# Start-up loading of the parameter table: the first norm gain gets its own early path, and the other vectors move to the Pool queue and are transposed after the first product

A Trainium2 kernel in raw Bass, reviewed for correctness before it was run.

## The reference

~~~python
import jax, jax.numpy as jnp
from jax import lax
import numpy as np
D_MODEL = 2048
BATCH = 1
SEQ = 256
DEPTH = 1
CHUNK = 64
N_MEM = 256
RMS_EPS = 1e-6
RW_HEADS = 16
RW_HEAD_DIM = 64
RW_WIDTH = RW_HEADS * RW_HEAD_DIM
RW_DECAY_LORA = 64
RW_AAA_LORA = 64
RW_GATE_LORA = 160
RW_GN_EPS = 64e-5
RW_COLS = 3 * RW_WIDTH + RW_DECAY_LORA + RW_AAA_LORA + RW_GATE_LORA
GDN_QK_HEADS = 4
GDN_V_HEADS = 8
GDN_HEAD_DIM = 128
GDN_QK_WIDTH = GDN_QK_HEADS * GDN_HEAD_DIM
GDN_V_WIDTH = GDN_V_HEADS * GDN_HEAD_DIM
GDN_CONV = 4
GDN_CONV_CH = 2 * GDN_QK_WIDTH + GDN_V_WIDTH
GDN_COLS = GDN_CONV_CH + GDN_V_WIDTH + 2 * GDN_V_HEADS
N_BRANCH = 2
BRANCH_WIDTH = 1024
GATE_COLS = N_BRANCH * D_MODEL
IN_COLS = RW_COLS + GDN_COLS + GATE_COLS
MEM_HEADS = 4
MEM_HEAD_DIM = D_MODEL // MEM_HEADS
D_FF = 5632
kernel_name = "rwkv7_gdn_macaron_hybrid"
def _split(t, sizes):
    return jnp.split(t, [int(s) for s in np.cumsum(sizes)[:-1]], axis=-1)
def _rmsnorm(x, g, eps=RMS_EPS):
    xf = x.astype(jnp.float32)
    y = xf * lax.rsqrt(jnp.mean(xf * xf, axis=-1, keepdims=True) + eps)
    return (y * g.astype(jnp.float32)).astype(x.dtype)
def _l2norm(x, eps=1e-6):
    xf = x.astype(jnp.float32)
    return xf * lax.rsqrt(jnp.sum(xf * xf, axis=-1, keepdims=True) + eps)
def _swiglu_ffn(x, norm_g, w_gate, w_up, w_down):
    h = _rmsnorm(x, norm_g)
    return (jax.nn.silu(h @ w_gate) * (h @ w_up)) @ w_down
def _token_shift(x):
    return jnp.pad(x, ((0, 0), (1, 0), (0, 0)))[:, :-1]
def _causal_depthwise_conv(x, w):
    K, C = w.shape
    return lax.conv_general_dilated(
        x, w[:, None, :], window_strides=(1,), padding=[(K - 1, 0)],
        dimension_numbers=("NWC", "WIO", "NWC"), feature_group_count=C)
def _rwkv7_recurrence(r, w, k, v, a, b):
    B_, T, H, N = r.shape
    def step(S, inp):
        r_t, w_t, k_t, v_t, a_t, b_t = inp
        sa = jnp.einsum("bhij,bhj->bhi", S, a_t)
        S = S * w_t[:, :, None, :] + sa[..., None] * b_t[:, :, None, :] + v_t[..., None] * k_t[:, :, None, :]
        return S, jnp.einsum("bhij,bhj->bhi", S, r_t)
    xs = tuple(jnp.moveaxis(t, 1, 0) for t in (r, w, k, v, a, b))
    _, y = lax.scan(step, jnp.zeros((B_, H, N, N), jnp.float32), xs)
    return jnp.moveaxis(y, 0, 1)
def _rwkv7_branch(cols, shift_mu, w0, w2, a0, a2, g2, k_k, k_a, r_k, ln_w, ln_b):
    B_, T, _ = cols.shape
    cols = cols + (_token_shift(cols) - cols) * shift_mu
    r, k, v, wl, al, gl = _split(cols, (RW_WIDTH, RW_WIDTH, RW_WIDTH, RW_DECAY_LORA, RW_AAA_LORA, RW_GATE_LORA))
    w_log = -jax.nn.softplus(-(w0 + jnp.tanh(wl) @ w2)) - 0.5
    a = jax.nn.sigmoid(a0 + al @ a2)
    g = jax.nn.sigmoid(gl) @ g2
    def heads(t):
        return t.reshape(B_, T, RW_HEADS, RW_HEAD_DIM).astype(jnp.float32)
    kk = _l2norm(heads(k * k_k))
    k = k * (1 + (a - 1) * k_a)
    r_h, k_h, v_h, a_h = heads(r), heads(k), heads(v), heads(a)
    decay = jnp.exp(-jnp.exp(heads(w_log)))
    y = _rwkv7_recurrence(r_h, decay, k_h, v_h, -kk, kk * a_h)
    mu = jnp.mean(y, axis=-1, keepdims=True)
    var = jnp.mean(jnp.square(y - mu), axis=-1, keepdims=True)
    y = ((y - mu) * lax.rsqrt(var + RW_GN_EPS)).reshape(B_, T, RW_WIDTH)
    y = y * ln_w.astype(jnp.float32) + ln_b.astype(jnp.float32)
    bonus = jnp.sum(r_h * k_h * r_k.astype(jnp.float32), axis=-1, keepdims=True) * v_h
    y = y + bonus.reshape(B_, T, RW_WIDTH)
    return (y * g.astype(jnp.float32)).astype(cols.dtype)
def _chunked_gated_delta_rule(q, k, v, g, beta):
    B_, T, H, Dk = q.shape
    Dv = v.shape[-1]
    nc = T // CHUNK
    def to_chunks(t):
        return t.reshape((B_, nc, CHUNK, H) + t.shape[3:]).swapaxes(2, 3)
    q, k, v, g, beta = map(to_chunks, (q, k, v, g, beta))
    gc = jnp.cumsum(g, axis=-1)
    idx = jnp.arange(CHUNK)
    lower = idx[:, None] >= idx[None, :]
    strict = idx[:, None] > idx[None, :]
    diff = gc[..., :, None] - gc[..., None, :]
    decay = jnp.where(lower, jnp.exp(jnp.where(lower, diff, 0.0)), 0.0)
    k_beta = k * beta[..., None]
    v_beta = v * beta[..., None]
    m = jnp.where(strict, jnp.einsum("bnhid,bnhjd->bnhij", k_beta, k) * decay, 0.0)
    tri = m + jnp.eye(CHUNK, dtype=m.dtype)
    u = lax.linalg.triangular_solve(tri, v_beta, left_side=True, lower=True, unit_diagonal=True)
    w = lax.linalg.triangular_solve(tri, k_beta * jnp.exp(gc)[..., None], left_side=True, lower=True, unit_diagonal=True)
    a_qk = jnp.where(lower, jnp.einsum("bnhid,bnhjd->bnhij", q, k) * decay, 0.0)
    def step(S, inp):
        q_c, k_c, u_c, w_c, a_c, gc_c = inp
        v_new = u_c - jnp.einsum("bhld,bhde->bhle", w_c, S)
        o = (jnp.einsum("bhld,bhde->bhle", q_c * jnp.exp(gc_c)[..., None], S)
             + jnp.einsum("bhij,bhje->bhie", a_c, v_new))
        g_last = gc_c[..., -1]
        S = (S * jnp.exp(g_last)[..., None, None]
             + jnp.einsum("bhld,bhle->bhde", k_c * jnp.exp(g_last[..., None] - gc_c)[..., None], v_new))
        return S, o
    xs = tuple(jnp.moveaxis(t, 1, 0) for t in (q, k, u, w, a_qk, gc))
    _, o = lax.scan(step, jnp.zeros((B_, H, Dk, Dv), jnp.float32), xs)
    return o.transpose(1, 0, 3, 2, 4).reshape(B_, T, H, Dv)
def _gdn_branch(cols, conv_w, a_log, dt_bias, norm_w):
    B_, T, _ = cols.shape
    qkv, z, b_raw, a_raw = _split(cols, (GDN_CONV_CH, GDN_V_WIDTH, GDN_V_HEADS, GDN_V_HEADS))
    qkv = jax.nn.silu(_causal_depthwise_conv(qkv.astype(jnp.float32), conv_w.astype(jnp.float32)))
    q, k, v = _split(qkv, (GDN_QK_WIDTH, GDN_QK_WIDTH, GDN_V_WIDTH))
    rep = GDN_V_HEADS // GDN_QK_HEADS
    q = jnp.repeat(_l2norm(q.reshape(B_, T, GDN_QK_HEADS, GDN_HEAD_DIM)), rep, axis=2) * (GDN_HEAD_DIM ** -0.5)
    k = jnp.repeat(_l2norm(k.reshape(B_, T, GDN_QK_HEADS, GDN_HEAD_DIM)), rep, axis=2)
    v = v.reshape(B_, T, GDN_V_HEADS, GDN_HEAD_DIM)
    beta = jax.nn.sigmoid(b_raw.astype(jnp.float32))
    g = -jnp.exp(a_log.astype(jnp.float32)) * jax.nn.softplus(a_raw.astype(jnp.float32) + dt_bias.astype(jnp.float32))
    o = _chunked_gated_delta_rule(q, k, v, g, beta)
    z = z.reshape(B_, T, GDN_V_HEADS, GDN_HEAD_DIM).astype(jnp.float32)
    o = o * lax.rsqrt(jnp.mean(o * o, axis=-1, keepdims=True) + RMS_EPS) * norm_w.astype(jnp.float32) * jax.nn.silu(z)
    return o.reshape(B_, T, GDN_V_WIDTH).astype(cols.dtype)
def _memory_cross_attention(h, mem, q_norm, kv_norm, w_mq, w_mk, w_mv, w_mo):
    B_, T, _ = h.shape
    hq = _rmsnorm(h, q_norm)
    mkv = _rmsnorm(mem, kv_norm)
    q = (hq @ w_mq).reshape(B_, T, MEM_HEADS, MEM_HEAD_DIM)
    k = (mkv @ w_mk).reshape(B_, -1, MEM_HEADS, MEM_HEAD_DIM)
    v = (mkv @ w_mv).reshape(B_, -1, MEM_HEADS, MEM_HEAD_DIM)
    s = jnp.einsum("bthd,bmhd->bhtm", q, k).astype(jnp.float32) * (MEM_HEAD_DIM ** -0.5)
    p = jax.nn.softmax(s, axis=-1).astype(v.dtype)
    o = jnp.einsum("bhtm,bmhd->bthd", p, v).reshape(B_, T, D_MODEL)
    return o @ w_mo
def setup_inputs(seed: int = 0) -> dict:
    key = jax.random.key(seed)
    ks = iter(jax.random.split(key, 48))
    L = DEPTH
    def nrm(shape, scale):
        return jax.random.normal(next(ks), shape, jnp.float32) * scale
    def gain(shape):
        return 1.0 + nrm(shape, 0.02)
    def unif(shape, lo, hi):
        return jax.random.uniform(next(ks), shape, jnp.float32, lo, hi)
    dt = jnp.exp(unif((L, GDN_V_HEADS), float(np.log(1e-3)), float(np.log(1e-1))))
    return {
        "x": nrm((BATCH, SEQ, D_MODEL), 1.0),
        "mem": nrm((BATCH, N_MEM, D_MODEL), 1.0),
        "ffn1_norm": gain((L, D_MODEL)),
        "ffn1_w_gate": nrm((L, D_MODEL, D_FF), D_MODEL ** -0.5),
        "ffn1_w_up": nrm((L, D_MODEL, D_FF), D_MODEL ** -0.5),
        "ffn1_w_down": nrm((L, D_FF, D_MODEL), D_FF ** -0.5),
        "mix_norm": gain((L, D_MODEL)),
        "w_in": nrm((L, D_MODEL, IN_COLS), D_MODEL ** -0.5),
        "rw_shift_mu": unif((L, RW_COLS), 0.0, 1.0),
        "rw_w0": unif((L, RW_WIDTH), -6.0, -1.0),
        "rw_w2": nrm((L, RW_DECAY_LORA, RW_WIDTH), 0.1 * RW_DECAY_LORA ** -0.5),
        "rw_a0": nrm((L, RW_WIDTH), 0.1),
        "rw_a2": nrm((L, RW_AAA_LORA, RW_WIDTH), 0.1 * RW_AAA_LORA ** -0.5),
        "rw_g2": nrm((L, RW_GATE_LORA, RW_WIDTH), RW_GATE_LORA ** -0.5),
        "rw_k_k": 0.85 + nrm((L, RW_WIDTH), 0.02),
        "rw_k_a": 1.0 + nrm((L, RW_WIDTH), 0.02),
        "rw_r_k": nrm((L, RW_HEADS, RW_HEAD_DIM), 0.1),
        "rw_ln_w": gain((L, RW_WIDTH)),
        "rw_ln_b": nrm((L, RW_WIDTH), 0.01),
        "gdn_conv_w": nrm((L, GDN_CONV, GDN_CONV_CH), GDN_CONV ** -0.5),
        "gdn_a_log": jnp.log(unif((L, GDN_V_HEADS), 1.0, 16.0)),
        "gdn_dt_bias": dt + jnp.log(-jnp.expm1(-dt)),
        "gdn_norm_w": gain((L, GDN_HEAD_DIM)),
        "w_lift": nrm((L, N_BRANCH, BRANCH_WIDTH, D_MODEL), BRANCH_WIDTH ** -0.5),
        "w_out": nrm((L, D_MODEL, D_MODEL), D_MODEL ** -0.5),
        "mem_q_norm": gain((L, D_MODEL)),
        "mem_kv_norm": gain((L, D_MODEL)),
        "w_mq": nrm((L, D_MODEL, D_MODEL), D_MODEL ** -0.5),
        "w_mk": nrm((L, D_MODEL, D_MODEL), D_MODEL ** -0.5),
        "w_mv": nrm((L, D_MODEL, D_MODEL), D_MODEL ** -0.5),
        "w_mo": nrm((L, D_MODEL, D_MODEL), D_MODEL ** -0.5),
        "ffn2_norm": gain((L, D_MODEL)),
        "ffn2_w_gate": nrm((L, D_MODEL, D_FF), D_MODEL ** -0.5),
        "ffn2_w_up": nrm((L, D_MODEL, D_FF), D_MODEL ** -0.5),
        "ffn2_w_down": nrm((L, D_FF, D_MODEL), D_FF ** -0.5),
        "final_norm": gain((D_MODEL,)),
    }
def reference(x, mem, ffn1_norm, ffn1_w_gate, ffn1_w_up, ffn1_w_down,
              mix_norm, w_in, rw_shift_mu, rw_w0, rw_w2, rw_a0, rw_a2, rw_g2,
              rw_k_k, rw_k_a, rw_r_k, rw_ln_w, rw_ln_b,
              gdn_conv_w, gdn_a_log, gdn_dt_bias, gdn_norm_w,
              w_lift, w_out,
              mem_q_norm, mem_kv_norm, w_mq, w_mk, w_mv, w_mo,
              ffn2_norm, ffn2_w_gate, ffn2_w_up, ffn2_w_down, final_norm):
    B_, T, _ = x.shape
    h = x
    for l in range(DEPTH):
        h = h + 0.5 * _swiglu_ffn(h, ffn1_norm[l], ffn1_w_gate[l], ffn1_w_up[l], ffn1_w_down[l])
        u = _rmsnorm(h, mix_norm[l])
        proj = u @ w_in[l]
        rw_cols, gdn_cols, gate_cols = _split(proj, (RW_COLS, GDN_COLS, GATE_COLS))
        y_rw = _rwkv7_branch(rw_cols, rw_shift_mu[l], rw_w0[l], rw_w2[l], rw_a0[l], rw_a2[l], rw_g2[l],
                             rw_k_k[l], rw_k_a[l], rw_r_k[l], rw_ln_w[l], rw_ln_b[l])
        y_gdn = _gdn_branch(gdn_cols, gdn_conv_w[l], gdn_a_log[l], gdn_dt_bias[l], gdn_norm_w[l])
        gates = jax.nn.sigmoid(gate_cols.reshape(B_, T, N_BRANCH, D_MODEL))
        merged = (gates[:, :, 0] * (y_rw @ w_lift[l, 0])
                  + gates[:, :, 1] * (y_gdn @ w_lift[l, 1]))
        h = h + merged @ w_out[l]
        h = h + _memory_cross_attention(h, mem, mem_q_norm[l], mem_kv_norm[l], w_mq[l], w_mk[l], w_mv[l], w_mo[l])
        h = h + 0.5 * _swiglu_ffn(h, ffn2_norm[l], ffn2_w_gate[l], ffn2_w_up[l], ffn2_w_down[l])
    return _rmsnorm(h, final_norm)
_drawn_inputs = setup_inputs
def setup_inputs(seed=0):
    import zlib
    import numpy as np
    out = dict(_drawn_inputs(seed))
    spreads = {}
    factors = {'ffn1_norm': 6.025,
     'mix_norm': 3.916,
     'rw_w2': 42.349,
     'rw_a0': 4.67,
     'rw_a2': 4.778,
     'rw_k_k': 200.0,
     'rw_k_a': 8.0,
     'rw_ln_w': 200.0,
     'rw_ln_b': 200.0,
     'gdn_norm_w': 36.435,
     'mem_q_norm': 8.0,
     'mem_kv_norm': 23.552,
     'ffn2_norm': 34.488,
     'final_norm': 24.489}
    for name, (base, spread) in spreads.items():
        noise = np.random.default_rng([zlib.crc32(name.encode()), seed]).standard_normal(out[name].shape)
        drawn = base * np.exp(spread * noise) if base else spread * noise
        out[name] = __import__('jax').numpy.asarray(drawn.astype(out[name].dtype))
    for name, factor in factors.items():
        out[name] = (out[name] * factor).astype(out[name].dtype)
    return out
~~~

## The kernel before

This version passed the check below.

Parts that the change does not touch are left out, as marked.

~~~python
from contextlib import ExitStack
import concourse.bass as bass
from concourse import mybir
F32 = mybir.dt.float32
F32R = mybir.dt.float32r
ALU = mybir.AluOpType
ACT = mybir.ActivationFunctionType
AX_X = mybir.AxisListType.X
ds = bass.ds
P = 128
T = 256
TT = T // P
D = 2048
KT = D // P
F = 5632
FT = F // P
CW = 512
SK = 2
RING = 4
NFC = F // CW
NDC = D // CW
RMS_EPS = 1e-6
C = 64
NCH = T // C
RW = 1024
RH = 64
RW_GN_EPS = 64e-5
LORA_D, LORA_A, LORA_G = 64, 64, 160
LORA = LORA_D + LORA_A + LORA_G
RW_COLS = 3 * RW + LORA
GH = 128
GHV = 8
GQ = 512
GV = 1024
CONV = 4
# ... lines 36 to 39 left out
AUXW = LORA + 2 * GHV
MH = 4
MHD = D // MH
MHK = MHD // P
HALVES = 2
EXP_HALF = 0.6065306597126334
PRM_LIST = [("ffn1_norm", KT), ("mix_norm", KT), ("mem_q_norm", KT), ("mem_kv_norm", KT), ("ffn2_norm", KT),
# ... lines 47 to 49 left out
PRM = {}
# ... lines 51 to 57 left out
NPRM = _at
STEPS = {
# ... lines 60 to 78 left out
SLOTS_ACT = {
# ... lines 80 to 93 left out
SLOTS_DVE = {
# ... lines 95 to 163 left out
def build(nc, A):
    prods, turns, nats = plan()
    with ExitStack() as ctx:
        sems = {}
        def sem(name):
            if name not in sems:
                sems[name] = ctx.enter_context(nc.semaphore(name))
            return sems[name]
        base = -(-nc.sbuf_base // 64) * 64
        ctx.enter_context(nc.sbuf_tensor("slab", [P, 207 * 256], F32))
        def at(name, kib, shape, dt=F32):
            return nc.alloc_sbuf_tensor_at(name, [P] + shape, dt, offset=int(base + kib * 1024))
        h = at("h", 0, [TT, D])
        raw = at("raw", 16, [RING, SK, CW])
# ... lines 178 to 180 left out
        xlo = at("xlo", 80, [KT, T], F32R)
        ident = at("ident", 96, [P])
        ones = at("ones", 96.5, [P])
        headones = at("headones", 97, [P])
# ... lines 185 to 189 left out
        eye2 = at("eye2", 104.75, [C])
        prm = at("prm", 98.75, [NPRM])
        scanmask = at("scanmask", 99.75, [T])
        gr = at("gr", 100.75, [4, T])
        AR = 105
        hhi = at("hhi", AR, [FT, T], F32R)
        hlo = at("hlo", AR + 44, [FT, T], F32R)
        nat = at("nat", 193, [TT, CW])
        gs = at("gs", 197, [TT, CW])
        xf = at("xf", 201, [4, T])
        ss = at("ss", 205, [TT, NDC])
        ssum = at("ssum", 205.0625, [TT])
        rms = at("rms", 205.125, [TT])
        rstd = at("rstd", 205.1875, [TT])
        epsn = at("epsn", 205.25, [1])
        scal = at("scal", 205.5, [16 * 24])
        pp = ctx.enter_context(nc.psum_tensor("pp", [P, 4, CW], F32))
        pa = ctx.enter_context(nc.psum_tensor("pa", [P, 4, T], F32))
        pb = ctx.enter_context(nc.psum_tensor("pb", [P, 4, T], F32))
        def pair(par):
            return pp[:, 2 * par:2 * par + 2, :]
        LOADED = [sem(f"loaded{s}") for s in range(RING)]
        whi_ready, wlo_ready, slot_used = sem("whi_ready"), sem("wlo_ready"), sem("slot_used")
        nat_ready, turned, xf_ready = sem("nat_ready"), sem("turned"), sem("xf_ready")
        hi_ready, x_ready = sem("hi_ready"), sem("x_ready")
        sumsq_ready, ms_ready, rms_ready = sem("sumsq_ready"), sem("ms_ready"), sem("rms_ready")
        X_LOADED = [sem(f"x_loaded{c}") for c in range(NDC)]
        PRM_LOADED = [sem(f"prm_loaded{g}") for g in range(2)]
        prm_clear = sem("prm_clear")
        rstd_ready, ident_ready = sem("rstd_ready"), sem("ident_ready")
        consts_ready, prm_turned, prm_ready = sem("consts_ready"), sem("prm_turned"), sem("prm_ready")
        stored = sem("stored")
        two_pieces = [prods[k][0]["slot"] for k in ("aux", "gdn0", "gdn1")]
        def slot_of(base_slot, j, i=0):
            n = base_slot + j
            twice = sum(min(max((n - first) // RING + 1, 0), 2) for first in two_pieces)
            return n % RING, n + 16 * i, 16 * (n // RING + 1 + twice) + 64 * i
        def wait_pair(eng, need):
            if need is not None:
                eng.wait_ge(sem(need[0]), need[1])
        def load_slot(sp, src, base_slot, j, i=0, width=CW):
            s, n, _ = slot_of(base_slot, j, i)
            if not (isinstance(n, int) and n < RING):
                sp.wait_ge(wlo_ready, n - RING + 1)
            dst = raw[:, s, :, :] if width == CW else raw[:, s, :, 0:width]
            sp.dma_start(dst, src).then_inc(LOADED[s], 16)
        def split_hi(act, base_slot, j, i=0, width=CW):
# ... lines 237 to 241 left out
        def split_lo(dve, base_slot, j, i=0, width=CW):
            s, n, _ = slot_of(base_slot, j, i)
            dve.wait_ge(whi_ready, n + 1)
            nc.vector.tensor_tensor(wlo[:, s, :, 0:width], raw[:, s, :, 0:width],
                                    whi[:, s, :, 0:width].bitcast(F32), ALU.subtract).then_inc(wlo_ready, 1)
        def multiply(pe, pr, free, acts, i=0, width=CW, k0=0, ahead_of=()):
# ... lines 248 to 253 left out
        def multiply_normed(pe, pr, free, tag, live, ahead, width=CW):
            t, s = turns[tag]
            for c in range(NDC - len(live), min(ahead, NDC)):
                turn_h(pe, t + c, c, live[c - NDC])
            wait_pair(pe, free)
# ... lines 259 to 281 left out
        BG = [pr for phase in ("gdn1", "rw0", "rw1", "gates") for pr in prods[phase]]
        BGN = len(BG) * (KT // SK)
# ... lines 284 to 330 left out
        def take(dve, t, s, gain=None):
# ... lines 332 to 335 left out
            if gain is None:
                nc.vector.tensor_copy(xf[:, :, :], pa[:, :, :]).then_inc(xf_ready, 1)
            else:
                for kk in range(4):
# ... lines 340 to 344 left out
        def x_lo(dve, s, dst_hi, dst_lo):
            dve.wait_ge(hi_ready, s + 1)
            nc.vector.tensor_tensor(dst_lo, xf[:, :, :], dst_hi.bitcast(F32), ALU.subtract).then_inc(x_ready, 1)
        def sumsq(act, src, q, c):
            if NDC * q + c > 0:
# ... lines 350 to 354 left out
        def norm_root(act, q):
            act.wait_ge(ms_ready, q + 1)
            nc.scalar.activation(rms[:, :], ssum[:, :], ACT.Sqrt, bias=epsn[:, 0:1], scale=1.0 / D).then_inc(rms_ready, 1)
        def norm_sum(dve, q):
            dve.wait_ge(sumsq_ready, NDC * (q + 1))
            nc.vector.tensor_reduce(ssum[:, :], ss[:, :, :], AX_X, ALU.add).then_inc(ms_ready, 1)
        def norm_recip(dve, q):
            dve.wait_ge(rms_ready, q + 1)
            nc.vector.reciprocal(rstd[:, :], rms[:, :]).then_inc(rstd_ready, 1)
            dve.wait_ge(rstd_ready, q + 1)
        def norm_scale(dve, q):
# ... lines 366 to 373 left out
        EARLY = RING + 2
        def x_take(dve, tag, gain, c):
            t, s = turns[tag]
            take(dve, t + c, s + c, PRM[gain] + 4 * c)
        def x_low(dve, tag, c):
            x_lo(dve, turns[tag][1] + c, xhi[:, 4 * c:4 * c + 4, :], xlo[:, 4 * c:4 * c + 4, :])
# ... lines 380 to 402 left out
        def scaled_silu(act, dst, par):
            for tt in range(TT):
                op = nc.scalar.activation(dst[:, tt, :], pp[:, 2 * par + tt, :], ACT.Silu, scale=rstd[:, tt:tt + 1])
            return op
        def scaled_take(dve, dst, par, width=CW):
            for tt in range(TT):
                op = nc.vector.tensor_scalar(dst[:, tt, 0:width], pp[:, 2 * par + tt, 0:width], rstd[:, tt:tt + 1], None, ALU.mult)
            return op
        chain = {}
        def link(eng, ins):
# ... lines 413 to 415 left out
            eng.wait_ge(sem(name), chain[name])
        dve_engine, act_engine, pool_engine = type(nc.vector), type(nc.scalar), type(nc.gpsimd)
        def x_load(sp, c):
            cols = slice(c * CW, (c + 1) * CW)
            sp.dma_start(h[:, :, cols], A["x"][0].rearrange("(t p) d -> p t d", p=P)[:, :, cols]).then_inc(X_LOADED[c], 16)
        def ffn_load(sp, tag, w_gate, w_up, w_down):
            gu, dn = prods[tag + "gu"], prods[tag + "dn"]
# ... lines 423 to 428 left out
                        src = w[j * SK * P:(j + 1) * SK * P, ds(i * CW, CW)].rearrange("(k p) n -> p k n", p=P)
                        load_slot(sp, src, gu[m]["slot"], j, i)
            chunk(0, ((0, 0), (2, 1), (4, 2), (4, 3)) if tag == "f1" else ())
            with sp.Fori(1, NFC) as i:
                chunk(i)
            for c in range(NDC):
                for j in range(FT // SK):
                    src = w_down[j * SK * P:(j + 1) * SK * P, c * CW:(c + 1) * CW].rearrange("(k p) n -> p k n", p=P)
                    load_slot(sp, src, dn[c]["slot"], j)
        def ready_of(pr):
            return sem(pr["released"][0]), pr["released"][1]
        def ffn_pe(pe, tag, then=None):
            gu, dn = prods[tag + "gu"], prods[tag + "dn"]
            t0, s0 = turns[tag + "act"]
            n0 = nats[tag + "act"]
            if tag == "f1":
                live = [(X_LOADED[c], 16) for c in range(NDC)]
                multiply_normed(pe, gu[0], gu[0]["free"], "f1norm", live, 1)
                prm_turn(pe, 1)
            else:
                multiply_normed(pe, gu[0], gu[0]["free"], "f2norm", [ready_of(prods["mo"][3])], 2)
            multiply(pe, gu[1], gu[1]["free"], (xhi, xlo))
            with pe.Fori(1, NFC) as i:
                multiply(pe, gu[0], (gu[0]["released"][0], gu[0]["released"][1] + i - 1), (xhi, xlo), i)
                turn(pe, t0 + i - 1, n0 + i - 1)
                multiply(pe, gu[1], ("nat_ready", n0 + i), (xhi, xlo), i)
            pe.wait_ge(x_ready, s0 + NFC - 1)
            for c in range(NDC):
                late = ((RING, lambda: turn(pe, t0 + NFC - 1, n0 + NFC - 1)),
                        (FT // SK - 2, lambda: pe.wait_ge(x_ready, s0 + NFC))) if c == 0 else ()
                if c > 0 and then is not None:
                    late = ((6, lambda: turn_h(pe, turns[then][0] + c - 1, c - 1, ready_of(dn[c - 1]))),)
                multiply(pe, dn[c], dn[c]["free"], (hhi, hlo), ahead_of=late)
        def ffn_act(act, tag, then=None):
            gu, dn = prods[tag + "gu"], prods[tag + "dn"]
            t0, s0 = turns[tag + "act"]
            n0 = nats[tag + "act"]
            def chunk(i, first):
# ... lines 467 to 469 left out
                for j in range(KT // SK):
# ... lines 471 to 476 left out
                    if j == 4:
# ... lines 478 to 480 left out
                        act.wait_ge(nat_ready, n0 + i)
                        scaled_silu(act, gs, gu[0]["par"]).then_inc(sem(gu[0]["released"][0]), 1)
            chunk(0, True)
            with act.Fori(1, NFC) as i:
# ... lines 485 to 495 left out
        def ffn_dve(dve, tag, then=None, gain=None):
            gu, dn = prods[tag + "gu"], prods[tag + "dn"]
            t0, s0 = turns[tag + "act"]
            def gated(i):
                dve.wait_ge(slot_used, gu[1]["done"] + 16 * i)
                dve.wait_ge(sem(gu[0]["released"][0]), gu[0]["released"][1] + i)
                dve.wait_ge(turned, t0 + i)
                for tt in range(TT):
                    op = nc.vector.scalar_tensor_tensor(nat[:, tt, :], pp[:, 2 * gu[1]["par"] + tt, :], rstd[:, tt:tt + 1], gs[:, tt, :],
                                                        ALU.mult, ALU.mult)
                op.then_inc(nat_ready, 1)
            def chunk(i, first):
                if not first:
                    for j in range(KT // SK):
                        split_lo(dve, gu[0]["slot"], j, i)
                        if j == 4:
                            gated(i - 1)
                for j in range(KT // SK):
                    split_lo(dve, gu[1]["slot"], j, i)
                    if j == 1 and first and tag == "f1":
                        prm_take(dve, 1)
                    if j == 2 and first and tag == "f1":
                        norm_sum(dve, 0)
                    if j == 3 and first and tag == "f1":
                        norm_recip(dve, 0)
                    if j == 2 and not first:
                        take(dve, t0 + i - 1, s0 + i - 1)
                    if j == 6 and not first:
                        x_lo(dve, s0 + i - 1, hhi[:, ds(4 * i - 4, 4), :], hlo[:, ds(4 * i - 4, 4), :])
            chunk(0, True)
            with dve.Fori(1, NFC) as i:
                chunk(i, False)
            for c in range(NDC):
                for j in range(FT // SK):
                    split_lo(dve, dn[c]["slot"], j)
                    if c == 0 and j == 3:
                        gated(NFC - 1)
                    if c == 0 and j == 6:
                        take(dve, t0 + NFC - 1, s0 + NFC - 1)
# ... lines 535 to 544 left out
        def final_gain(dve, c, dst):
            dve.wait_ge(sem("fgain_loaded"), 16)
            dve.wait_ge(sumsq_ready, NDC * 5 + c + 1)
            cols = slice(c * CW, (c + 1) * CW)
            nc.vector.tensor_tensor(dst, h[:, :, cols], fgain[:, cols].unsqueeze(1).to_broadcast([P, TT, CW]),
                                    ALU.mult).then_inc(sem("gained"), 1)
        def residual(dve, pr, c, scale):
            dve.wait_ge(slot_used, pr["done"])
            hc = h[:, :, c * CW:(c + 1) * CW]
            nc.vector.scalar_tensor_tensor(hc, pair(pr["par"]), scale, hc, ALU.mult, ALU.add).then_inc(sem(pr["released"][0]), 1)
        auxt = at("auxt", AR, [3, T + 1])
        lora = at("lora", AR + 3.25, [3, T])
# ... lines 557 to 644 left out
        proj = nc.dram_tensor("proj", (17, T, CW), F32, kind="Internal").ap()
        row_dram = nc.dram_tensor("row_dram", (2, GHV, T), F32, kind="Internal").ap()
        y_turned = nc.dram_tensor("y_turned", (16, P, T), F32, kind="Internal").ap()
# ... lines 648 to 654 left out
        INV_MM, INV_DVE, INV_ACT = 11, 6, 5
# ... lines 656 to 787 left out
        AUX = prods["aux"][0]
        BEFORE_AUX = 3
# ... lines 790 to 815 left out
        def aux_dve(dve):
# ... lines 817 to 826 left out
            dve.wait_ge(sem("aux_turned"), 1)
            dve.wait_ge(sem("gdn_loaded"), 32)
            v_.tensor_copy(beta_t[0:GHV, :], pa[0:GHV, 3, :]).then_inc(sem("aux_parts"), 1)
            link(dve, v_.tensor_scalar(sp_a[0:GHV, :], pb[0:GHV, 0, :], dtb, None, ALU.add))
            link(dve, v_.tensor_scalar(gc_t[0:GHV, :], sp_a[0:GHV, :], -1.0, None, ALU.mult))
            v_.tensor_tensor(sp_b[0:GHV, :], sp_a[0:GHV, :], gc_t[0:GHV, :], ALU.max).then_inc(sem("aux_parts"), 1)
            v_.tensor_copy(auxt[:, 0:2, 1:T + 1], pa[:, 0:2, :])
            link(dve, v_.tensor_copy(auxt[0:32, 2, 1:T + 1], pa[0:32, 2, :]))
# ... lines 835 to 848 left out
        def scalars_dve(dve):
            dve.wait_ge(sem("aux_turned"), 2)
            nc.vector.tensor_copy(scal[:, 0:32], pb[:, 2, 0:32]).then_inc(sem("scalars_ready"), 1)
        def aux_act(act):
            first = prods["gdn0"][0]["slot"]
# ... lines 854 to 858 left out
            split_hi(act, first, 7)
            act.wait_ge(sem("gdn_loaded"), 32)
            link(act, nc.scalar.activation(nal, nal, ACT.Exp))
            act.wait_ge(sem("aux_parts"), 2)
# ... lines 863 to 955 left out
        def gdn_act(act, hf):
# ... lines 957 to 979 left out
            if hf > 0:
                bg("z")
                act.wait_ge(sem("z_loaded"), 16)
                nc.scalar.activation(zg[:, :, :], zg[:, :, :], ACT.Silu).then_inc(sem("z_act"), 1)
            bg("conv")
            act.wait_ge(sem("g_conv"), 2 * hf + 1)
# ... lines 986 to 988 left out
            act.wait_ge(sem("g_conv"), 2 * n)
            nc.scalar.activation(vg[:, :, :], vg[:, :, :], ACT.Silu).then_inc(sem("g_vact"), 1)
            bg("ln")
            act.wait_ge(sem("g_norms"), n)
# ... lines 993 to 1024 left out
        def gdn_dve(dve, hf):
# ... lines 1026 to 1071 left out
            link(dve, op)
            v_.tensor_scalar(dec[:, :, :], dec[:, :, :], 0.0, None, ALU.min).then_inc(sem("g_diff"), 1)
            bg("norms")
            dve.wait_ge(sem("g_conv"), 2 * n)
# ... lines 1076 to 1154 left out
            if hf > 0:
                dve.wait_ge(sem("y_stored"), 16 * hf)
            v_.tensor_scalar(xf[:, :, :], pa[:, :, :], prm[:, PRM["gdn_norm"]:PRM["gdn_norm"] + 1], None, ALU.mult).then_inc(sem("y_ready"), 1)
            bg("y")
            dve.wait_ge(sem("y_ready"), n)
# ... lines 1160 to 1369 left out
        def rw_dve(dve, hf):
# ... lines 1371 to 1474 left out
            dve.wait_ge(sem("r_centsq"), n)
            v_.tensor_reduce(msum[:, :], gs[:, :, :].rearrange("p t (h c) -> p (t h) c", c=RH), AX_X, ALU.add).then_inc(sem("r_var"), 1)
            bg("std")
            dve.wait_ge(sem("r_std"), n)
# ... lines 1479 to 1506 left out
        def lift_pe(pe):
            L = prods["lift"]
# ... lines 1509 to 1525 left out
        def lift_act(act):
            L = prods["lift"]
# ... lines 1528 to 1551 left out
        def y_lo(dve, n, src, tiles):
            dve.wait_ge(sem("y_hi"), n)
            nc.vector.tensor_tensor(ylo[:, tiles, :], src, yhi[:, tiles, :].bitcast(F32), ALU.subtract).then_inc(sem("y_split"), 1)
        def lift_dve(dve):
            L = prods["lift"]
# ... lines 1557 to 1596 left out
        def attn_pe(pe):
            O, KV, Q, MO = prods["out"], prods["mkv"], prods["mq"], prods["mo"]
# ... lines 1599 to 1663 left out
        def attn_act(act):
            O, KV, Q, MO = prods["out"], prods["mkv"], prods["mq"], prods["mo"]
# ... lines 1666 to 1721 left out
        def attn_dve(dve):
            O, KV, Q, MO = prods["out"], prods["mkv"], prods["mq"], prods["mo"]
# ... lines 1724 to 1813 left out
            for g in range(MH + 1):
                if g < MH:
                    dve.wait_ge(sem("p_scores"), g + 1)
                    link(dve, v_.tensor_reduce(mx[:, g, :], bank[2 + g % 2], AX_X, ALU.max))
                    v_.tensor_scalar(nmx[:, g, :], mx[:, g, :], -MHD ** -0.5, None, ALU.mult).then_inc(sem("p_max"), 1)
                    dve.wait_ge(sem("p_exp"), g + 1)
# ... lines 1820 to 1838 left out
                        x_take(dve, "f2norm", "ffn2_norm", c - 1)
                    if c > 0 and j == 7:
                        x_low(dve, "f2norm", c - 1)
        fgain = at("fgain", 64, [D])
        def out_cols(c):
            return A["out"][0].rearrange("(t p) d -> p t d", p=P)[:, :, c * CW:(c + 1) * CW]
        def next_hi(act, phase):
            for j in range(RING):
                split_hi(act, prods[phase][0]["slot"], j)
        def next_lo(dve, phase):
            for j in range(RING):
                split_lo(dve, prods[phase][0]["slot"], j)
        def store_y(sp, tile, n):
            sp.wait_ge(sem("y_ready"), n)
            sp.dma_start(y_turned[tile:tile + 4].rearrange("k p t -> p k t"), xf[:, :, :]).then_inc(sem("y_stored"), 16)
        def last_sumsq(act, pr, q):
            act.wait_ge(sem(pr["released"][0]), pr["released"][1])
            sumsq(act, h, q, NDC - 1)
        def prm_turn(pe, g):
            pe.wait_ge(PRM_LOADED[g], 16 * sum(r // P == g for r in PRM.values()))
            nc.tensor.transpose(pb[:, 0, g * P:(g + 1) * P], nat[:, g, 0:P], ident[:, :]).then_inc(prm_turned, 1)
        def prm_take(dve, g):
            dve.wait_ge(prm_turned, g + 1)
            cols = slice(g * P, min((g + 1) * P, NPRM))
            nc.vector.tensor_copy(prm[:, cols], pb[:, 0, cols]).then_inc(prm_ready, 1)
            dve.wait_ge(prm_ready, g + 1)
        block = ctx.enter_context(nc.Block())
        @block.gpsimd
        def _(pool):
            g = nc.gpsimd
            g.memset(nat[:, :, :], 0.0).then_inc(prm_clear, 1)
            pool.wait_ge(prm_clear, 1)
            link(pool, g.memset(epsn[:, :], RMS_EPS))
            link(pool, g.memset(ident[:, :], 0.0))
            g.affine_select(out=ident[:, :], in_=ident[:, :], compare_op=ALU.not_equal, fill=1.0, base=0,
                            pattern=[[-1, P]], channel_multiplier=1).then_inc(ident_ready, 1)
            pool.wait_ge(ident_ready, 1)
            link(pool, g.memset(ones[:, :], 1.0))
            link(pool, g.memset(headones[:, :], 0.0))
            link(pool, g.memset(eye[:, :], 0.0))
            for c in range(2):
                rows = slice(c * C, (c + 1) * C)
                link(pool, g.memset(headones[rows, rows], 1.0))
                link(pool, g.affine_select(out=eye[rows, :], in_=eye[rows, :], compare_op=ALU.not_equal, fill=1.0, base=0,
                                           pattern=[[-1, C]], channel_multiplier=1))
                for mask, op, pattern in ((m_inc, ALU.is_ge, [[1, C]]), (m_up, ALU.is_gt, [[1, C]]),
                                          (m_upo, ALU.is_gt, [[16, C // 16], [0, 16]])):
                    link(pool, g.affine_select(out=mask[rows, :], in_=ones[rows, 0:C], compare_op=op, fill=0.0, base=0,
                                               pattern=pattern, channel_multiplier=-1))
            link(pool, g.tensor_tensor(m_upd[:, :], m_up[:, :], m_upo[:, :], ALU.subtract))
            link(pool, g.tensor_tensor(eye2[:, :], eye[:, :], eye[:, :], ALU.add))
            link(pool, g.memset(scanmask[:, :], 1.0))
            g.memset(scanmask[:, :].rearrange("p (c t) -> p c t", t=C)[:, :, 0:1], 0.0).then_inc(consts_ready, 1)
            def fetch_rows(hf, *free):
                for name, value in free:
                    pool.wait_ge(sem(name), value)
                for m, (dst, loaded) in enumerate(((gr, "gr_loaded"), (bb, "bb_loaded"))):
                    src = row_dram[m, 4 * hf:4 * hf + 4].rearrange("(o h) t -> o h t", o=1).to_broadcast([P, 4, T])
                    g.dma_start(dst[:, :, :], src).then_inc(sem(loaded), 16)
            pool.wait_ge(sem("beta_ready"), 1)
            g.dma_start(row_dram[1], beta_t[0:GHV, :]).then_inc(sem("rows_stored"), 16)
            pool.wait_ge(sem("gc_ready"), 1)
            g.dma_start(row_dram[0], gc_t[0:GHV, :]).then_inc(sem("rows_stored"), 16)
            pool.wait_ge(sem("rows_stored"), 32)
            fetch_rows(0)
            def fetch(q, dst, loaded, *free):
                pool.wait_ge(sem("spooled"), 16 * (q + 1))
                for name, value in free:
                    pool.wait_ge(sem(name), value)
                g.dma_start(dst[:, :, :], proj[q].rearrange("(t p) c -> p t c", p=P)).then_inc(sem(loaded), 16)
            fetch(0, gs, "gs_loaded")
            fetch_rows(1, ("g_kb", 1), ("g_eg", 1))
            fetch(1, vnat, "vnat_loaded", ("g_mats", 1))
            fetch(2, zg, "z_loaded", ("g_out", 1))
            store_y(pool, 8, 1)
            fetch(3, gs, "gs_loaded", ("mix_turned", 3))
            for hf in range(HALVES):
                cols = slice(hf * CW, (hf + 1) * CW)
                if hf == 0:
                    pool.wait_ge(sem("g_eg"), HALVES)
                    pool.wait_ge(sem("inv_dve0"), INV_DVE * HALVES)
                else:
                    pool.wait_ge(sem("inv_dve0"), INV_DVE * (HALVES + 1))
                    pool.wait_ge(sem("inv_dve1"), INV_DVE)
                g.dma_start(wa2[0:LORA_D, :], A["rw_w2"][0][:, cols]).then_inc(sem("lora_loaded"), 16)
                g.dma_start(wa2[LORA_D:P, :], A["rw_a2"][0][:, cols]).then_inc(sem("lora_loaded"), 16)
                g.dma_start(g2a[:, :], A["rw_g2"][0][0:P, cols]).then_inc(sem("lora_loaded"), 16)
                g.dma_start(g2b[0:32, :], A["rw_g2"][0][P:LORA_G, cols]).then_inc(sem("lora_loaded"), 16)
                fetch(4 + 3 * hf, nat, "nat_loaded", ("g_out_turned", HALVES) if hf == 0 else ("r_out_turned", 1))
                store_y(pool, 12 if hf == 0 else 0, HALVES + hf)
                fetch(5 + 3 * hf, gs, "gs_loaded", ("mix_turned", 5 + 3 * hf))
                if hf == 0:
                    fetch(6, gs, "gs_loaded", ("r_var", 1))
            pool.wait_ge(sem("r_y"), NCH * HALVES)
            pool.wait_ge(sem("r_state"), (NCH + 1) * HALVES)
            pool.wait_ge(sem("y_stored"), 16 * (HALVES + 1))
            for tiles, loaded in ((slice(8, 16), "deltanet_loaded"), (slice(0, 4), "rwkv_loaded")):
                g.dma_start(yf[:, tiles, :], y_turned[tiles].rearrange("k p t -> p k t")).then_inc(sem(loaded), 16)
            for c in range(NDC):
# ... lines 1938 to 1940 left out
                fetch(9 + NDC + c, gates_of[c % 2][1], gate_loaded("b", c), free)
            pool.wait_ge(slot_used, prods["f2dn"][0]["slot"])
            g.dma_start(fgain[:, :], A["final_norm"].rearrange("(m d) -> m d", m=1).to_broadcast([P, D])).then_inc(sem("fgain_loaded"), 16)
        @block.sync
        def _(sp):
            ffn_load(sp, "f1", A["ffn1_w_gate"][0], A["ffn1_w_up"][0], A["ffn1_w_down"][0])
            def weights(w, cols, pr, rows0=0):
                for j in range(pr["ns"]):
                    rows = slice(rows0 + j * SK * P, rows0 + (j + 1) * SK * P)
                    load_slot(sp, w[rows, cols].rearrange("(k p) n -> p k n", p=P), pr["slot"], j)
            w_in = A["w_in"][0]
            for j in range(KT // SK):
# ... lines 1953 to 1972 left out
            for c in range(NDC):
                for m in range(2):
                    weights(A["w_lift"][0, 1 - m], slice(c * CW, (c + 1) * CW), prods["lift"][2 * c + m])
                if c == 0:
                    sp.wait_ge(sem("y_split"), 2)
                    for tt in range(TT):
                        sp.dma_start(msb[:, tt, :], A["mem"][0, tt * P:(tt + 1) * P, :]).then_inc(sem("mem_loaded"), 16)
            for phase, ws in (("out", ("w_out",)), ("mkv", ("w_mk", "w_mv")), ("mq", ("w_mq",)), ("mo", ("w_mo",))):
                for m, w in enumerate(ws):
                    for c in range(NDC):
                        weights(A[w][0], slice(c * CW, (c + 1) * CW), prods[phase][NDC * m + c])
            ffn_load(sp, "f2", A["ffn2_w_gate"][0], A["ffn2_w_up"][0], A["ffn2_w_down"][0])
            for c in range(1, NDC):
                sp.wait_ge(sem("out_ready"), c)
                sp.dma_start(out_cols(c), nat[:, :, :] if c == NDC - 1 else h[:, :, c * CW:(c + 1) * CW]).then_inc(stored, 16)
            sp.wait_ge(stored, 16 * NDC)
        @block.scalar
        def _(act):
            act.wait_ge(prm_clear, 1)
            for g in range(2):
                for name, src, m in prm_sources(A):
                    r = PRM[name]
                    if r // P == g:
                        act.dma_start(nat[r % P:r % P + m, g, 0:src.shape[-1]], src).then_inc(PRM_LOADED[g], 16)
            for cell, name in ((dtb, "gdn_dt_bias"), (nal, "gdn_a_log")):
                act.dma_start(cell, A[name][0].rearrange("(g m) -> g m", m=1)).then_inc(sem("gdn_loaded"), 16)
            first = prods["f1gu"][0]["slot"]
            split_hi(act, first, 0)
            x_high(act, "f1norm", 0)
            split_hi(act, first, 1)
            split_hi(act, first, 2)
            x_high(act, "f1norm", 1)
            split_hi(act, first, 3)
            split_hi(act, first, 4)
            x_high(act, "f1norm", 2)
            split_hi(act, first, 5)
            x_high(act, "f1norm", 3)
            split_hi(act, first, 6)
            sumsq(act, h, 0, 0)
            split_hi(act, first, 7)
            sumsq(act, h, 0, 1)
            ffn_act(act, "f1", "mixnorm")
            for j in range(RING):
                split_hi(act, AUX["slot"], j, width=AUXW)
# ... lines 2017 to 2028 left out
            norm_act(act, 4, "f2norm", prods["f2gu"][0])
            ffn_act(act, "f2")
            last = prods["f2dn"][3]
            nc.scalar.preload_act_table(ACT.Sqrt)
            for tt in range(TT):
                act.wait_ge(sem(last["released"][0]), last["released"][1] + tt)
                op = nc.scalar.activation(gs[:, tt, :], h[:, tt, 3 * CW:4 * CW], ACT.Square, accum_out=ss[:, tt, 3:4])
            op.then_inc(sumsq_ready, 1)
            norm_root(act, 5)
            act.wait_ge(rstd_ready, 6)
            act.wait_ge(sem("gained"), 1)
            for tt in range(TT):
                op = nc.scalar.activation(h[:, tt, 0:CW], h[:, tt, 0:CW], ACT.Copy, scale=rstd[:, tt:tt + 1])
            op.then_inc(sem("first_out_ready"), 1)
            act.wait_ge(sem("first_out_ready"), 1)
            act.dma_start(out_cols(0), h[:, :, 0:CW]).then_inc(stored, 16)
        @block.vector
        def _(dve):
            prm_take(dve, 0)
            first = prods["f1gu"][0]["slot"]
            for c in range(NDC):
                x_take(dve, "f1norm", "ffn1_norm", c)
                split_lo(dve, first, 2 * c)
                x_low(dve, "f1norm", c)
                split_lo(dve, first, 2 * c + 1)
            ffn_dve(dve, "f1", "mixnorm", "mix_norm")
            for j in range(RING):
                split_lo(dve, AUX["slot"], j, width=AUXW)
            residual(dve, prods["f1dn"][3], 3, 0.5)
            norm_dve(dve, 1, "mixnorm", "mix_norm", AUX, AUXW)
            next_lo(dve, "gdn0")
            aux_dve(dve)
            for hf in range(HALVES):
                gdn_dve(dve, hf)
            for hf in range(HALVES):
                rw_dve(dve, hf)
            lift_dve(dve)
# ... lines 2066 to 2070 left out
            last = prods["f2dn"][3]
            dve.wait_ge(slot_used, last["done"])
            for tt in range(TT):
                hc = h[:, tt, 3 * CW:4 * CW]
                nc.vector.scalar_tensor_tensor(hc, pair(last["par"])[:, tt, :], 0.5, hc, ALU.mult, ALU.add).then_inc(sem(last["released"][0]), 1)
            dve.wait_ge(sem(last["released"][0]), last["released"][1] + 1)
            nc.vector.tensor_tensor(nat[:, :, :], h[:, :, 3 * CW:4 * CW], fgain[:, 3 * CW:4 * CW].unsqueeze(1).to_broadcast([P, TT, CW]),
                                    ALU.mult).then_inc(sem("gained"), 1)
            norm_scale(dve, 5)
            dve.wait_ge(sem("gained"), NDC)
            for c in range(1, NDC):
                part = nat[:, :, :] if c == NDC - 1 else h[:, :, c * CW:(c + 1) * CW]
                for tt in range(TT):
                    op = nc.vector.tensor_scalar(part[:, tt, :], part[:, tt, :], rstd[:, tt:tt + 1], None, ALU.mult)
                op.then_inc(sem("out_ready"), 1)
        @block.tensor
        def _(pe):
            pe.wait_ge(ident_ready, 1)
            prm_turn(pe, 0)
            ffn_pe(pe, "f1", "mixnorm")
            aux_pe(pe)
            for hf in range(HALVES):
                gdn_pe(pe, hf)
            for hf in range(HALVES):
                rw_pe(pe, hf)
            lift_pe(pe)
            attn_pe(pe)
            ffn_pe(pe, "f2")
def prm_sources(A):
    def rows(v):
        return v.rearrange("(m p) -> m p", p=P)
    mu = A["rw_shift_mu"][0]
    wide = 3 * RW
    out = [("ffn1_norm", rows(A["ffn1_norm"][0]), KT), ("mix_norm", rows(A["mix_norm"][0]), KT),
           ("mem_q_norm", rows(A["mem_q_norm"][0]), KT), ("mem_kv_norm", rows(A["mem_kv_norm"][0]), KT),
           ("ffn2_norm", rows(A["ffn2_norm"][0]), KT), ("mu_rkv", rows(mu[0:wide]), wide // P),
           ("mu_wa", rows(mu[wide:wide + P]), 1), ("mu_g0", rows(mu[wide + P:wide + 2 * P]), 1),
# ... lines 2108 to 2114 left out
_INS = ['x', 'mem', 'ffn1_norm', 'ffn1_w_gate', 'ffn1_w_up', 'ffn1_w_down', 'mix_norm', 'w_in', 'rw_shift_mu', 'rw_w0',
        'rw_w2', 'rw_a0', 'rw_a2', 'rw_g2', 'rw_k_k', 'rw_k_a', 'rw_r_k', 'rw_ln_w', 'rw_ln_b', 'gdn_conv_w',
        'gdn_a_log', 'gdn_dt_bias', 'gdn_norm_w', 'w_lift', 'w_out', 'mem_q_norm', 'mem_kv_norm', 'w_mq', 'w_mk',
        'w_mv', 'w_mo', 'ffn2_norm', 'ffn2_w_gate', 'ffn2_w_up', 'ffn2_w_down', 'final_norm']
def kernel(**inputs):
# ... lines 2120 to 2124 left out
    for name in _INS:
        a = np.ascontiguousarray(inputs[name])
        arrays[f"in_{name}"] = a
        aps[name] = nc.dram_tensor(f"in_{name}", a.shape, mybir.dt.from_np(a.dtype), kind="ExternalInput").ap()
    aps["out"] = nc.dram_tensor("out", (1, T, D), F32, kind="ExternalOutput").ap()
# ... lines 2130 to 2133 left out
~~~

## The change

The first product needs only the `ffn1_norm` gain, yet the kernel used to wait for a whole group of small parameter loads before it could start. The change loads that gain alone into `gs` from the ScalarE queue, transposes it into its own PSUM slice and copies it to `prm[:, 0:KT]`. All other vectors of the parameter table are loaded from the Pool queue behind the first product, are transposed right after it and copied during the second. ScalarE is freed from issuing some twenty DMAs and preloads the Silu table instead.

~~~diff
--- before.py
+++ after.py
@@ -214,9 +214,8 @@
         hi_ready, x_ready = sem("hi_ready"), sem("x_ready")
         sumsq_ready, ms_ready, rms_ready = sem("sumsq_ready"), sem("ms_ready"), sem("rms_ready")
         X_LOADED = [sem(f"x_loaded{c}") for c in range(NDC)]
         PRM_LOADED = [sem(f"prm_loaded{g}") for g in range(2)]
-        prm_clear = sem("prm_clear")
         rstd_ready, ident_ready = sem("rstd_ready"), sem("ident_ready")
         consts_ready, prm_turned, prm_ready = sem("consts_ready"), sem("prm_turned"), sem("prm_ready")
         stored = sem("stored")
         two_pieces = [prods[k][0]["slot"] for k in ("aux", "gdn0", "gdn1")]
@@ -443,8 +442,9 @@
             n0 = nats[tag + "act"]
             if tag == "f1":
                 live = [(X_LOADED[c], 16) for c in range(NDC)]
                 multiply_normed(pe, gu[0], gu[0]["free"], "f1norm", live, 1)
+                prm_turn(pe, 0)
                 prm_turn(pe, 1)
             else:
                 multiply_normed(pe, gu[0], gu[0]["free"], "f2norm", [ready_of(prods["mo"][3])], 2)
             multiply(pe, gu[1], gu[1]["free"], (xhi, xlo))
@@ -512,8 +512,9 @@
                             gated(i - 1)
                 for j in range(KT // SK):
                     split_lo(dve, gu[1]["slot"], j, i)
                     if j == 1 and first and tag == "f1":
+                        prm_take(dve, 0)
                         prm_take(dve, 1)
                     if j == 2 and first and tag == "f1":
                         norm_sum(dve, 0)
                     if j == 3 and first and tag == "f1":
@@ -1853,27 +1854,40 @@
             sp.dma_start(y_turned[tile:tile + 4].rearrange("k p t -> p k t"), xf[:, :, :]).then_inc(sem("y_stored"), 16)
         def last_sumsq(act, pr, q):
             act.wait_ge(sem(pr["released"][0]), pr["released"][1])
             sumsq(act, h, q, NDC - 1)
+        def gain_turn(pe):
+            pe.wait_ge(sem("gain_loaded"), 16)
+            nc.tensor.transpose(pb[:, 2, 0:KT], gs[0:KT, 0, 0:P], ident[0:KT, 0:KT]).then_inc(prm_turned, 1)
+        def gain_take(dve):
+            dve.wait_ge(prm_turned, 1)
+            nc.vector.tensor_copy(prm[:, 0:KT], pb[:, 2, 0:KT]).then_inc(prm_ready, 1)
+            dve.wait_ge(prm_ready, 1)
         def prm_turn(pe, g):
-            pe.wait_ge(PRM_LOADED[g], 16 * sum(r // P == g for r in PRM.values()))
+            pe.wait_ge(PRM_LOADED[g], 16 * sum(r // P == g for r in PRM.values() if r > 0))
             nc.tensor.transpose(pb[:, 0, g * P:(g + 1) * P], nat[:, g, 0:P], ident[:, :]).then_inc(prm_turned, 1)
         def prm_take(dve, g):
-            dve.wait_ge(prm_turned, g + 1)
-            cols = slice(g * P, min((g + 1) * P, NPRM))
+            dve.wait_ge(prm_turned, g + 2)
+            cols = slice(max(g * P, KT), min((g + 1) * P, NPRM))
             nc.vector.tensor_copy(prm[:, cols], pb[:, 0, cols]).then_inc(prm_ready, 1)
-            dve.wait_ge(prm_ready, g + 1)
+            dve.wait_ge(prm_ready, g + 2)
         block = ctx.enter_context(nc.Block())
         @block.gpsimd
         def _(pool):
             g = nc.gpsimd
-            g.memset(nat[:, :, :], 0.0).then_inc(prm_clear, 1)
-            pool.wait_ge(prm_clear, 1)
-            link(pool, g.memset(epsn[:, :], RMS_EPS))
             link(pool, g.memset(ident[:, :], 0.0))
             g.affine_select(out=ident[:, :], in_=ident[:, :], compare_op=ALU.not_equal, fill=1.0, base=0,
                             pattern=[[-1, P]], channel_multiplier=1).then_inc(ident_ready, 1)
             pool.wait_ge(ident_ready, 1)
+            link(pool, g.memset(nat[:, :, 0:P], 0.0))
+            link(pool, g.memset(epsn[:, :], RMS_EPS))
+            for half in range(2):
+                for name, src, m in prm_sources(A):
+                    r = PRM[name]
+                    if r // P == half and r > 0:
+                        g.dma_start(nat[r % P:r % P + m, half, 0:src.shape[-1]], src).then_inc(PRM_LOADED[half], 16)
+            for cell, name in ((dtb, "gdn_dt_bias"), (nal, "gdn_a_log")):
+                g.dma_start(cell, A[name][0].rearrange("(g m) -> g m", m=1)).then_inc(sem("gdn_loaded"), 16)
             link(pool, g.memset(ones[:, :], 1.0))
             link(pool, g.memset(headones[:, :], 0.0))
             link(pool, g.memset(eye[:, :], 0.0))
             for c in range(2):
@@ -1987,16 +2001,10 @@
                 sp.dma_start(out_cols(c), nat[:, :, :] if c == NDC - 1 else h[:, :, c * CW:(c + 1) * CW]).then_inc(stored, 16)
             sp.wait_ge(stored, 16 * NDC)
         @block.scalar
         def _(act):
-            act.wait_ge(prm_clear, 1)
-            for g in range(2):
-                for name, src, m in prm_sources(A):
-                    r = PRM[name]
-                    if r // P == g:
-                        act.dma_start(nat[r % P:r % P + m, g, 0:src.shape[-1]], src).then_inc(PRM_LOADED[g], 16)
-            for cell, name in ((dtb, "gdn_dt_bias"), (nal, "gdn_a_log")):
-                act.dma_start(cell, A[name][0].rearrange("(g m) -> g m", m=1)).then_inc(sem("gdn_loaded"), 16)
+            act.dma_start(gs[0:KT, 0, 0:P], A["ffn1_norm"][0].rearrange("(m p) -> m p", p=P)).then_inc(sem("gain_loaded"), 16)
+            nc.scalar.preload_act_table(ACT.Silu)
             first = prods["f1gu"][0]["slot"]
             split_hi(act, first, 0)
             x_high(act, "f1norm", 0)
             split_hi(act, first, 1)
@@ -2043,9 +2051,9 @@
             act.wait_ge(sem("first_out_ready"), 1)
             act.dma_start(out_cols(0), h[:, :, 0:CW]).then_inc(stored, 16)
         @block.vector
         def _(dve):
-            prm_take(dve, 0)
+            gain_take(dve)
             first = prods["f1gu"][0]["slot"]
             for c in range(NDC):
                 x_take(dve, "f1norm", "ffn1_norm", c)
                 split_lo(dve, first, 2 * c)
@@ -2085,9 +2093,9 @@
                 op.then_inc(sem("out_ready"), 1)
         @block.tensor
         def _(pe):
             pe.wait_ge(ident_ready, 1)
-            prm_turn(pe, 0)
+            gain_turn(pe)
             ffn_pe(pe, "f1", "mixnorm")
             aux_pe(pe)
             for hf in range(HALVES):
                 gdn_pe(pe, hf)
~~~

## The check

The check is the build for the chip, then a run in the instruction-level simulator with its race detector on. The run must end, and the outputs must be finite and agree with the reference within bounds. The ways it can end:

A. it passes
B. a data race: two accesses to the same memory (SBUF, PSUM or DRAM) that nothing orders, a PSUM bank conflict among them
C. a semaphore race: a wait that different increments can meet, or an increment or clear that is not ordered with a wait and can change what the wait sees
D. deadlock or hang: instructions wait on each other for ever, whether the build finds the cycle, the simulator stops, or the run times out
E. NaN or inf turns up in an output or on the way
F. wrong values: finite, but they differ from the reference by more than the check allows
G. a read of memory that was never written or still holds another tile's data, or an access out of bounds
H. the build refuses the kernel: no space, an operand or instruction that the hardware rules do not allow, or a check of the builder such as low-precision accumulation
I. the chip stops the program with an error

## The review, before the run

**Risk 1: PSUM bank of `pb[:, 0, :]`.** `pb` is `[P, 4, T]` in F32, so each `pb[:, k, :]` row is 1 KiB and one 2 KiB bank holds rows 0 and 1. `prm_turn(pe, 0)` writes `pb[:, 0, 0:128]` and `prm_turn(pe, 1)` writes `pb[:, 0, 128:256]`, both in the same bank.

In the old order, turn 0 came before everything. `prm_take(dve, 0)` then finished before DVE could produce the `x_ready` that the first product needs, and turn 1 followed that product. So DVE's read of turn 0 was ordered before PE's write of turn 1.

Now the two turns sit back to back in `ffn_pe`. `prm_take(dve, 0)` waits for `prm_turned >= 2`, which is met as soon as turn 0 completes. PE goes straight on to turn 1, whose only wait is `PRM_LOADED[1]`. Nothing makes turn 1 wait for the copy of `pb[:, 0, 16:128]`: `prm_ready` is waited on only by DVE in the code shown. The bytes are disjoint, but the bank and all four quadrants are shared.

The PSUM page of the Trainium skill says a TensorE write and a VectorE read of one bank and quadrant must be ordered even for disjoint columns, because the hardware raises a collision instead of stalling.

The overlap is likely in time too. DVE reaches the take after `split_lo` of slot 9. That needs whi slot 9, which with a ring of four presumably needs slot 5 multiplied. PE still has slots 6 and 7 to do, so DVE is probably already parked when turn 0 signals. Only a late `PRM_LOADED[1]` would separate the two. Waiting for `prm_turned >= 3` before the first copy, or putting turn 1 in another bank, would close this.

**Semaphore counts.** `prm_turned` is raised to 1, 2 and 3 by PE in program order and waited for at 1, 2 and 3. `prm_ready` is the same on DVE. `PRM_LOADED[g]` drops `r == 0` in both the loads and the expected sum. `gdn_loaded` still receives 2 × 16 = 32. All are consistent.

**`gs`.** ScalarE's DMA writes it, PE reads it after `gain_loaded`, and ScalarE later reuses it. The reuse in the prologue comes after `x_high(act, "f1norm", 0)`. That needs `xf_ready` from DVE, which is behind `gain_take`, so the transpose's read is finished.

**`gain_turn`.** The input is `[16, 128]`, the identity `[16, 16]` and the output `[128, 16]`, so the shapes agree. It uses `pb[:, 2, ...]`, the other bank of `pb`, and `ident_ready` precedes it. Its copy is ordered before the later turns.

**`nat`.** The memset is narrowed to `nat[:, :, 0:P]`, exactly what the transposes read. `link` makes Pool wait for it before the DMAs. Rows 0 to 15 stay zero and their columns are skipped by `max(g * P, KT)`. The first `gated` write of `nat` follows `prm_take(dve, 1)`, hence both transposes.

**`epsn`.** Its memset now comes after `ident_ready`, so the old ordering is lost. A new chain exists: the linked memset, the Pool DMAs, `PRM_LOADED`, PE's turns, `prm_take`, `norm_sum`, `ms_ready`, then `norm_root`. This is safe.

**Early use of `prm`.** Before the late takes, `x_take` reads only columns 0 to 15, which `gain_take` fills and waits for.

**Deadlock.** Pool waits for nothing outside itself before these DMAs. PE's turns come after the eight slots of the first product, whose DVE work is in the prologue. DVE's late takes sit where take 1 already sat. No cycle.

**Build and numerics.** Pool already issues plain F32 DMAs, and `preload_act_table` is used elsewhere. The values are unchanged.

The least trusted place is the adjacent pair `prm_turn(pe, 0)` and `prm_turn(pe, 1)` against `prm_take(dve, 0)`. A pass needs the checker to ignore bank sharing between disjoint columns, or the group 1 loads to arrive late enough.

A 0.27, B 0.62, C 0.02, D 0.02, E 0.01, F 0.02, G 0.02, H 0.01, I 0.01

Forecast: B

## The result

The version failed with a data race.

~~~text
PsumBankConflict: PSUM bank conflict (core 0): DVE READ(pb) and the earlier PE WRITE(pb) both use PSUM bank 6, partitions 0-31, and nothing orders them: the earlier instruction is PE instruction #131 and engine DVE is only synchronized with PE instructions through #130. Two engines may not access one 2048-byte PSUM bank within the same 32-partition quadrant at the same time, reads included and whether or not their bytes overlap (here partitions 0-127 on PE and 0-127 on DVE): the bank is one single-ported RAM per partition and the hardware does not arbitrate. On trn2 the NEFF runs to completion and NRT reports TRAINIUM_NC_ERROR_TYPE_PSUM_COLLISION (NRT_EXEC_COMPLETED_WITH_ERR, code 1004), a colliding read can return corrupted data and a colliding Activation or DVE write is mostly dropped; measured for every pairing of a PE write, an Activation read or write and a DVE read or write in one block, clean across quadrants and across banks. Order the two with a semaphore wait, or put them on different banks. (neuron-cc's scheduler fences such pairs, in a pass concourse does not run; Tile serializes the accesses to each PSUM bank.)
Prior Instruction I-6994 :  PE Matmult wait:S[prm_loaded1]>=144 out=[dt.float32@pb_set+128:[[1024, 128], [1, 128]]] in=[dt.float32@ident_55_set:[[128, 128], [1, 128]], dt.float32@nat_69_set+512:[[1024, 128], [1, 128]]] start_tensor_calc=True stop_tensor_calc=True is_transpose=True tile_size=(128, 128) tile_position=(0, 0)  update:S[prm_turned]++1
Current Instruction I-4345 : DVE TensorCopy wait:S[prm_turned]>=2 out=[dt.float32@prm_64_set+16:[[249, 128], [1, 112]]] in=[dt.float32@pb_set+16:[[1024, 128], [1, 112]]]  update:S[prm_ready]++1
~~~

## The repair

A later version passed the same check. Against the failing version:

~~~diff
--- before.py
+++ after.py
@@ -1860,19 +1860,19 @@
             nc.tensor.transpose(pb[:, 2, 0:KT], gs[0:KT, 0, 0:P], ident[0:KT, 0:KT]).then_inc(prm_turned, 1)
         def gain_take(dve):
             dve.wait_ge(prm_turned, 1)
             nc.vector.tensor_copy(prm[:, 0:KT], pb[:, 2, 0:KT]).then_inc(prm_ready, 1)
             dve.wait_ge(prm_ready, 1)
         def prm_turn(pe, g):
             pe.wait_ge(PRM_LOADED[g], 16 * sum(r // P == g for r in PRM.values() if r > 0))
             nc.tensor.transpose(pb[:, 0, g * P:(g + 1) * P], nat[:, g, 0:P], ident[:, :]).then_inc(prm_turned, 1)
         def prm_take(dve, g):
-            dve.wait_ge(prm_turned, g + 2)
+            dve.wait_ge(prm_turned, 3)
             cols = slice(max(g * P, KT), min((g + 1) * P, NPRM))
             nc.vector.tensor_copy(prm[:, cols], pb[:, 0, cols]).then_inc(prm_ready, 1)
             dve.wait_ge(prm_ready, g + 2)
         block = ctx.enter_context(nc.Block())
         @block.gpsimd
         def _(pool):
             g = nc.gpsimd
             link(pool, g.memset(ident[:, :], 0.0))
             g.affine_select(out=ident[:, :], in_=ident[:, :], compare_op=ALU.not_equal, fill=1.0, base=0,
~~~

## Why

The fault is one PSUM bank shared by two transposes and a copy, with an order that covers only one of the transposes.

`pp` is `[P, 4, CW]` in F32, 8 KiB per partition, so it fills banks 0 to 3. `pa` takes 4 and 5, and `pb` takes 6 and 7. Each `pb[:, k, :]` row is 1 KiB, so rows 0 and 1 share bank 6. Both calls of `prm_turn` write row 0: columns 0 to 127 for `g = 0` and columns 128 to 255 for `g = 1`. This placement matches the "PSUM bank 6" of the message.

After the change PE runs `prm_turn(pe, 0)` and then `prm_turn(pe, 1)`. With `gain_turn` first, they raise `prm_turned` to 2 and 3. `prm_take(dve, 0)` waits with `dve.wait_ge(prm_turned, g + 2)`, that is for 2. That value means turn 0 is finished and says nothing about turn 1. Turn 1 waits only for `PRM_LOADED[1]` at 144, which is nine loads, and not for any DVE signal.

The report names exactly this pair. The prior instruction is the PE transpose with `wait:S[prm_loaded1]>=144` and output `pb_set+128`, PE instruction #131. The current one is the DVE copy with `wait:S[prm_turned]>=2`, reading 112 columns from `pb_set+16`; that width is `max(g * P, KT)` = 16 up to 128. DVE is synchronized with PE only through #130, which fits turn 0, the instruction whose increment reaches 2. The bytes are disjoint, but the bank and all four quadrants are the same.

The older version used the same row and the same kind of wait, yet was ordered. There `prm_take(dve, 0)` stood at the head of the DVE program, before the x tiles that the first product needs. Turn 1 came after that product, so the DVE read preceded it. The change moved take 0 to slot `j == 1` of the second product and placed turn 0 directly before turn 1. The old order went with that move.

The line of the repair that matters is `dve.wait_ge(prm_turned, 3)`. For `g = 0` it raises the wait from 2 to 3, so the copy starts only after both transposes are finished. For `g = 1` the old `g + 2` was already 3, so nothing changes there. This is a true cure: the missing wait is supplied by the increment on the later PE instruction. It adds no cycle, because neither turn waits for a `prm_take`, and the DVE work for the first product lies before both takes in the DVE program. It should delay little, since take 1 follows take 0 directly and needed 3 anyway.

`dve.wait_ge(prm_ready, g + 2)` is unchanged and has no part in the fault: it orders DVE with its own copies. The gain path lies in `pb[:, 2, ...]`, which is bank 7. The narrowed memset, the Pool DMAs and the Silu preload are not in the reported pair, and they stand unchanged in the version that passed.

The evidence does not show whether the two accesses overlapped in time in the simulator; the report says only that nothing orders them. Placing turn 1's output in another bank might also work, but was not run.

## On a chip

It could do harm on trn2: the PSUM page of the Trainium skill records that a TensorE write and a VectorE read in one bank and quadrant at once raise `PSUM_COLLISION` even at disjoint columns, and that the read mostly returns wrong data, here the parameters copied to `prm[:, 16:128]`. Whether the two would in fact coincide depends on when the group 1 loads land and when DVE reaches the copy; that was not run.

## The review in hindsight

The forecast was right, and the pair it named is the pair in the report. The deciding step was to convert rows to banks ("each `pb[:, k, :]` row is 1 KiB and one 2 KiB bank holds rows 0 and 1"). It then asked what the value 2 of `prm_turned` proves about turn 1. Comparing with the old order showed why a wait for turn 0 alone had been enough before. Its first suggested fix, waiting for 3 before the first copy, is the repair that passed.

One weak point: the review lets timing stand as a possible way to pass, in the remark that a pass could come if the loads "arrive late enough". The message objects that "nothing orders them". A late load would only put the DVE read before the PE write, and the review itself had noted that, in the code shown, only DVE waits for `prm_ready`. That case was not run, but it is no order either, so the 0.27 for a pass leaned partly on a weak ground.

## What to carry to other kernels

When a change moves PSUM producers next to each other or a consumer later, recompute which rows share a 2 KiB bank, and look for an order between every two accesses from different engines to that bank and quadrant, even where the columns are disjoint. Where one engine raises a counting semaphore in program order, as PE does here, work out which instruction each awaited value shows to be finished: a wait that covers the consumer's own data does not cover a later write to the same bank. Here the old order came from a chain of waits through the first product, which lay between the two calls; when a change takes such work out from between two calls, check whether the order it carried is still needed and what now supplies it.
